# A change to a kernel

A Trainium2 kernel in raw Bass. Each change is traced through the code before it is run; then its result is given, and at the end why.

## The inputs

From the reference program:

~~~python
D_MODEL = 1024
BATCH = 1
SEQ = 512
DEPTH = 1
CHUNK = 64
N_PREV_CHUNKS = 8
BAND_CHUNKS = N_PREV_CHUNKS + 1
N_HEADS = 16
HEAD_DIM = 64
D_ATTN = N_HEADS * HEAD_DIM
D_CONV = D_MODEL
CONV_WIDTH = 3
MAX_REL = 256
D_FF = 4 * D_MODEL
N_BRANCHES = 2
EPS = 1e-6
NEG_INF = -1e30
DEPTH_2 = 2
F32 = jnp.float32
N_MIXERS = 4
GRID_W = 64
MEM_LEN = 256
NORM_EPS = 1e-6
ATT_HEADS = 16
ATT_KV_HEADS = 4
ATT_HEAD_DIM = D_MODEL // ATT_HEADS
ATT_Q_W = ATT_HEADS * ATT_HEAD_DIM
ATT_KV_W = ATT_KV_HEADS * ATT_HEAD_DIM
ROPE_THETA = 10000.0
WINDOW = 128
ATT_BLOCK = 128
NA_ROWS_MAX = 8
NA_COLS = 16
NA_QCOLS = 16
NA_KCOLS = NA_QCOLS + NA_COLS
X_HEADS = 4
X_HEAD_DIM = 128
X_W = X_HEADS * X_HEAD_DIM
HG_KEY_DIM = 128
HG_HEADS = D_MODEL // HG_KEY_DIM
HG_VAL_DIM = D_MODEL // HG_HEADS
HG_W = HG_HEADS * HG_KEY_DIM
HG_CHUNK = 16
SSM_INNER = 2 * D_MODEL
SSM_HEAD_DIM = 64
SSM_HEADS = SSM_INNER // SSM_HEAD_DIM
SSM_GROUPS = 8
SSM_HEADS_PER_GROUP = SSM_HEADS // SSM_GROUPS
def setup_inputs(seed=0):
    out = dict(first_inputs(seed))
    for name, value in second_inputs(seed + 1).items():
        if name != "x":
            out[name + "_2"] = value
    return out
def setup_inputs(seed=0):
    import zlib
    import numpy as np
    out = dict(_drawn_inputs(seed))
    spreads = {}
    factors = {'q_norm_g': 8.0,
     'k_norm_g': 8.0,
     'conv_b': 4.901,
     'b_gate': 8.0,
     'mem_norm_g_2': 4.602,
     'a_sink_2': 8.0,
     'b_lb_logits_2': 60.632,
     'ffn_conv_b_2': 4.283,
     'b_norm_g_2': 8.0}
    for name, (base, spread) in spreads.items():
        noise = np.random.default_rng([zlib.crc32(name.encode()), seed]).standard_normal(out[name].shape)
        drawn = base * np.exp(spread * noise) if base else spread * noise
        out[name] = jnp.asarray(drawn.astype(out[name].dtype))
    for name, factor in factors.items():
        out[name] = (out[name] * factor).astype(out[name].dtype)
    return out
~~~

## The kernel

This version passes the check below. Parts that the changes do not touch are left out, as marked.

~~~python
import itertools
from contextlib import ExitStack
import numpy as np
import concourse.bass as bass
from concourse import mybir
F32 = mybir.dt.float32
F32R = mybir.dt.float32r
ALU = mybir.AluOpType
ACT = mybir.ActivationFunctionType
P = 128
T = 512
D = 1024
DT = D // P
BLOCKS = T // P
# ... lines 15 to 17 left out
RING = 6
SLOT_TILES = 8
BANKS = 4
# ... lines 21 to 24 left out
P_BUFS = 2 * (LOOK + 1)
# ... lines 26 to 28 left out
X_HEADS = 4
FF2 = 2816 // P
HG_HEADS, HG_CHUNK = 8, 16
CHUNKS = T // HG_CHUNK
# ... lines 33 to 69 left out
        self.name, self.cbs, self.kt = name, cbs, kt
        self.first_slot, self.first_cb, self.prev = first_slot, first_cb, prev
        self.slots = cbs * kt // SLOT_TILES
        self.lead = name in LEAD
# ... lines 74 to 80 left out
def place_accumulators(stages, names):
    last, turn = {}, 0
    for name in names:
        st = stages[name]
        st.banks, st.before = [], []
# ... lines 86 to 93 left out
class Order:
    def __init__(self, eng, own):
        self.eng, self.own, self.count, self.last = eng, own, {}, None
    def wait(self):
        if self.last is not None:
            self.eng.wait_ge(*self.last)
    def __call__(self, ins, sem=None):
        sem = self.own if sem is None else sem
        ins.then_inc(sem, 1)
        self.count[sem] = self.count.get(sem, 0) + 1
        self.last = (sem, self.count[sem])
# ... lines 105 to 109 left out
        self.first, self.tiles, self.second = first, tiles, second
    def __getitem__(self, index):
        _, k, cols = index
        return self.first[:, k, cols] if k < self.tiles else self.second[:, k - self.tiles, cols]
class Unit:
    def __init__(self, q, k, width, bias, scale, sink, v, out_part, out_cols, last, dst, heads_bias=None):
        self.q, self.k, self.width, self.bias, self.scale, self.sink = q, k, width, bias, scale, sink
        self.v, self.out_part, self.out_cols, self.last, self.dst = v, out_part, out_cols, last, dst
        self.heads_bias = heads_bias
def build(nc, stream, x_in, mem_in, consts_in, rope_in, params_in, masks_in, ext_in, out):
# ... lines 120 to 122 left out
    for name, cbs, kt in STAGES:
# ... lines 124 to 129 left out
    with ExitStack() as ctx:
        def sem(name):
            return ctx.enter_context(nc.semaphore(name))
        KB = 1024
# ... lines 134 to 136 left out
        w_raw = sb("w_raw", [RING, D], 0)
        w_lo = sb("w_lo", [RING, SLOT_TILES, P], 0, F32R)
        w_hi = sb("w_hi", [RING, SLOT_TILES, P], 24 * KB, F32R)
        x_res = sb("x_res", [DT, T], 48 * KB)
        h_hi = sb("h_hi", [DT, T], 64 * KB, F32R)
        h_lo = sb("h_lo", [DT, T], 80 * KB, F32R)
# ... lines 143 to 148 left out
        small = {}
        for name, n in [("zero", 1), ("k_g8", 1), ("half_gate_b", 16), ("lower", 16), ("one_less", 16), ("less_one", 16), ("eps_d", 1), ("eps_q", 1),
# ... lines 151 to 158 left out
        rope = sb("rope", [2, T], at)
        ffn_tmp = sb("ffn_tmp", [2, T], at)
        at += 4 * KB
        rstd_in = sb("rstd_in", [T], at)
        at += 2 * KB
        arena = at
        assert base + arena + 96 * KB <= nc.sbuf_usable_end, (base + arena + 96 * KB, nc.sbuf_usable_end)
# ... lines 166 to 171 stand in the diff
        qk = ar("qk", [2 * DT, T], 0)
        v_tok1 = ar("v_tok1", [BLOCKS, D], 32)
        o_all = ar("o_all", [DT, T], 0)
        o_lo1 = ar("o_lo1", [DT, T], 0, F32R)
        o_hi1 = ar("o_hi1", [DT, T], 32, F32R)
        y_conv = ar("y_conv", [DT, T], 48)
        y_lo = ar("y_lo", [DT, T], 48, F32R)
# ... lines 179 to 189 left out
        up_hi, up_lo = Joined(x0_hi, 1, h_hi[:, 1:, :]), Joined(x0_lo, 1, h_lo[:, 1:, :])
# ... lines 191 to 194 left out
        o_lo2 = ar("o_lo2", [12, T], 0, F32R)
# ... lines 196 to 204 left out
        hid_hi = ar("hid_hi", [FF2, T], 0, F32R)
        hid_lo = ar("hid_lo", [FF2, T], 44, F32R)
# ... lines 207 to 222 left out
        def const(name, n=P):
            c = CONST_COLS[name]
            return consts[:, c:c + n]
# ... lines 226 to 228 left out
        acc = [ctx.enter_context(nc.psum_tensor(f"acc{i}", [P, T], F32)) for i in range(BANKS)]
        ps_s = [ctx.enter_context(nc.psum_tensor(f"ps_s{i}", [P, T], F32)) for i in range(2)]
        ps_t = ctx.enter_context(nc.psum_tensor("ps_t", [P, T], F32))
        ps_o = ctx.enter_context(nc.psum_tensor("ps_o", [P, T], F32))
# ... lines 233 to 238 left out
        loaded = [sem(f"loaded{i}") for i in range(RING)]
# ... lines 240 to 242 left out
        split_made = sem("split_made")
# ... lines 244 to 247 left out
        banks = [*acc, *ps_s, ps_o]
# ... lines 249 to 252 left out
        h_ready = sem("h_ready")
        x_hi_made = sem("x_hi_made")
# ... lines 255 to 261 left out
        o_ready = sem("o_ready")
        y_ready = sem("y_ready")
        m_ready = sem("m_ready")
        u_ready = sem("u_ready")
        hid_ready = sem("hid_ready")
        x_ready = sem("x_ready")
        sq_ready = sem("sq_ready")
# ... lines 269 to 274 stand in the diff
        hid_made = sem("hid_made")
        hid_hi_made = sem("hid_hi_made")
# ... lines 277 to 283 stand in the diff
        vt_done = sem("vt_done")
        v_ready = sem("v_ready")
        rope_rot = sem("rope_rot")
        rope_done = sem("rope_done")
        s_ready = sem("s_ready")
        s_used = sem("s_used")
        p_ready = sem("p_ready")
# ... lines 291 to 324 left out
        for pair in range(HEADS // 2):
            for t, parity in itertools.product(range(BLOCKS), range(2)):
                h, off = 2 * pair + parity, HEAD_DIM * parity
                cols, last = slice(t * P, (t + 1) * P), parity == 1 and t == BLOCKS - 1
# ... lines 329 to 341 left out
        for layer in range(2):
            for h in range(X_HEADS):
                for t in range(BLOCKS):
                    units_x[layer].append(Unit(
# ... lines 346 to 348 left out
                        dst=o2[:, h + (0 if layer else DT), :]))
# ... lines 350 to 375 left out
        def _(sp):
            sp.dma_start(w_raw[:, 0, :], stream[0]).then_inc(loaded[0], 16)
            for i, part in enumerate(map(slice, X_CUTS[:-1], X_CUTS[1:])):
                sp.dma_start(x_res[:, part, :], x_in[:, part, :]).then_inc(x_loaded[i], 16)
# ... lines 380 to 384 left out
            with sp.Fori(1, n_slots // RING, 1) as it:
                for s in range(RING):
                    sp.wait_ge(slot_done, it * RING + (s + 1 - RING))
                    sp.dma_start(w_raw[:, s, :], stream[bass.ds(it * RING + s, 1)].rearrange("a p n -> p (a n)"))\
                        .then_inc(loaded[s], 16)
            for i in range(0, DT, 2):
                sp.wait_ge(x_ready, 3 * DT + i + 2)
                sp.dma_start(out[:, i:i + 2, :], x_res[:, i:i + 2, :]).then_inc(stored, 16)
            sp.wait_ge(stored, 16 * DT // 2)
        @block.gpsimd
        def _(pool):
            def split(slot):
                s = slot % RING
                pool.wait_ge(loaded[s], 16 * (slot // RING + 1))
# ... lines 399 to 403 left out
                nc.gpsimd.tensor_tensor(lo, raw, f32(hi), ALU.subtract).then_inc(split_made, 1)
            nc.gpsimd.memset(small["zero"][:], 0.0).then_inc(zero_made, 1)
# ... lines 406 to 416 left out
        def _(pe):
            n = {"sq": 0, "y": 0, "rms": 0, "v": 0, "unit": 0, "o": 0, "copied": 0, "h": 0, "x": 0}
            t_free = []
            def out_free():
                if n["copied"]:
                    pe.wait_ge(o_copied, n["copied"])
                if n["o"]:
                    pe.wait_ge(o_taken, n["o"])
# ... lines 425 to 428 left out
            def three_passes(st, ps, s, t, x_hi, x_lo, k, cols):
                hi, lo = w_hi[:, s, t, :], w_lo[:, s, t, :]
                nc.tensor.matmul(ps, hi, x_hi[:, k, 0:cols], start=(k == 0), stop=False)
                nc.tensor.matmul(ps, hi, x_lo[:, k, 0:cols], start=False, stop=False)
                mm = nc.tensor.matmul(ps, lo, x_hi[:, k, 0:cols], start=False, stop=(k == st.kt - 1))
                if t == SLOT_TILES - 1:
                    mm.then_inc(slot_done, 1)
            def bank_free(st, c):
                if st.before[c] is not None:
                    before, i = st.before[c]
                    pe.wait_ge(before.free, i + 1)
                elif st.name == "conv":
                    pe.wait_ge(stages["v1"].free, c + 1)
                elif c == BANKS:
                    pe.wait_ge(s_used, n["unit"])
                    out_free()
            def products(st, c, x_hi, x_lo, ready=None):
                bank_free(st, c)
                for k in range(st.kt):
                    tile = c * st.kt + k
                    if tile % SLOT_TILES == 0:
                        pe.wait_ge(split_made, st.first_slot + tile // SLOT_TILES + 1)
                    if ready is not None:
                        ready(k)
                    three_passes(st, banks[st.banks[c]][:], (st.first_slot + tile // SLOT_TILES) % RING,
                                 tile % SLOT_TILES, x_hi, x_lo, k, T)
            def lead_step(st, k, x_hi, x_lo, cols=T):
                for c in range(BANKS):
                    tile = k * BANKS + c
                    if k == 0:
                        bank_free(st, c)
                    if tile % SLOT_TILES == 0:
# ... lines 461 to 470 stand in the diff
                for tile in range(first, end):
                    c, k = divmod(tile, st.kt)
                    if k == 0:
                        bank_free(st, c)
                    if tile % SLOT_TILES == 0:
                        pe.wait_ge(split_made, st.first_slot + tile // SLOT_TILES + 1)
                    three_passes(st, banks[st.banks[c]][:, 0:cols], (st.first_slot + tile // SLOT_TILES) % RING,
                                 tile % SLOT_TILES, x_hi, x_lo, k, cols)
            def block_at(st, c, x_hi, x_lo):
                block_tiles(st, c * st.kt, (c + 1) * st.kt, x_hi, x_lo)
            def looped(st, body, x_hi, x_lo, ready=None, then=None):
                if st.lead:
                    lead(st, x_hi, x_lo, ready, then)
                else:
                    for j in range(body):
                        products(st, j, x_hi, x_lo, ready if j == 0 else None)
                for c in range(body, st.cbs):
                    block_at(st, c, x_hi, x_lo)
            def waits_for(sem_, first):
                return lambda k: pe.wait_ge(sem_, first + k + 1)
            def sum_square(i, tiles, ones, cols=T, sq=square):
                if i == 0:
                    n["rms"] += 1
                    take_t(rms_ready, n["rms"])
                pe.wait_ge(sq_ready, n["sq"] + 1)
                nc.tensor.matmul(ps_t[:, 0:cols], ones, sq[:, n["sq"] % sq.shape[1], 0:cols],
                                 start=(i == 0), stop=(i == tiles - 1)).then_inc(sq_used, 1)
                n["sq"] += 1
            def input_norm(k):
                for i in [k] if k < 5 else range(5, DT) if k == 5 else []:
                    sum_square(i, DT, const("ones"))
            def summed_norm():
# ... lines 503 to 509 stand in the diff
                    summed_norm()
            def transpose_v(st, c, src, blocks=BLOCKS):
                n["v"] += 1
                take_t(v_ready, n["v"])
                pe.wait_ge(st.free, c + 1)
                for b in range(blocks):
                    mm = nc.tensor.transpose(ps_t[:, b * P:(b + 1) * P], src[:, b * P:(b + 1) * P], const("ident"))
                mm.then_inc(vt_done, 1)
            def rotate(st, i):
                take_t(rope_done, i + 1)
                pe.wait_ge(st.free, i + 1)
                src = q_win[:, i, :] if i < DT else k_win[:, i - DT, :]
                nc.tensor.matmul(ps_t[:], const("rot"), src, start=True, stop=True).then_inc(rope_rot, 1)
            def scores(units, j):
# ... lines 524 to 529 left out
                for b in range(blocks):
                    cols = slice(b * P, (b + 1) * P)
                    for i, u in enumerate(pair):
                        mm = nc.tensor.matmul(ps_s[i][:, cols], u.q, u.k[:, cols], start=True, stop=True)
                        if b == blocks - 1:
                            mm.then_inc(s_ready, 1)
            def attention(units, p, p_t, also, begun=0):
                u0 = n["unit"]
                def turn(i):
# ... lines 539 to 541 left out
                    src = p[:, (u0 + i) % P_BUFS, :]
                    for b in range(u.width // P):
                        mm = nc.tensor.transpose(ps_t[:, b * P:(b + 1) * P], src[:, b * P:(b + 1) * P], const("ident"))
                    mm.then_inc(pt_made, 1)
                def weigh(j):
# ... lines 547 to 553 left out
                    for b, i in order if rows < P else sorted(order, key=lambda at: at[1]):
                        u = pair[i]
                        mm = nc.tensor.matmul(ps_o[u.out_part:u.out_part + rows, u.out_cols[0]:u.out_cols[1]], u.v[b],
                                              p_t[:, (u0 + 2 * j + i) % 2, b * P:(b + 1) * P],
                                              start=(b == 0), stop=(b == blocks - 1))
                        if b == blocks - 1:
                            mm.then_inc(pv_done, 1)
# ... lines 561 to 574 left out
            def tokens(g, x_hi, x_lo, ready, then):
                st = stages[TOKENS[g]]
                for s in range(st.slots):
                    slot = st.first_slot + s
                    pe.wait_ge(split_made, slot + 1)
                    for b in range(BLOCKS):
# ... lines 581 to 583 left out
                        for half in range(2):
# ... lines 585 to 592 left out
                            mm = nc.tensor.matmul(out_, x_hi[:, k, cols], lo, start=False, stop=(k == st.kt - 1))
                        if b == BLOCKS - 1:
                            mm.then_inc(slot_done, 1)
                        elif s == st.slots - 1:
                            mm.then_inc(tok_made, 1)
                        then(s * BLOCKS + b)
            def first_sums(at):
# ... lines 600 to 603 left out
                if at == 13:
                    take_t(rms_tok_made, 1)
                    pe.wait_ge(rms_ready, 1)
                    for b in range(BLOCKS):
                        mm = nc.tensor.transpose(ps_t[:, b * P:(b + 1) * P], rms[:, b * P:(b + 1) * P], const("ident"))
                    mm.then_inc(rms_turned, 1)
            def turn_tokens(g, at):
                if at in (2, 4, 6, 8):
# ... lines 612 to 615 left out
                    for c in range(BANKS):
                        cols = slice(c * P, (c + 1) * P)
                        mm = nc.tensor.transpose(ps_t[:, cols], qk_tok[:, i % 2, cols], const("ident"))
                    mm.then_inc(qk_turned, 1)
# ... lines 620 to 624 left out
            tokens(0, h_hi, h_lo, waits_for(h_ready, 0), first_sums)
            n["h"] += DT
            for g in range(1, 5):
                tokens(g, h_hi, h_lo, None, lambda at, g=g: turn_tokens(g - 1, at))
            tokens(5, h_hi, h_lo, None, first_scores)
            conv_st = stages["conv"]
            attention(units1, probs, probs_t, {
                i: [lambda i=i: block_tiles(conv_st, CONV_TILES * i, CONV_TILES * (i + 1), h_hi, h_lo)] for i in range(len(units1))}, LOOK)
            looped(stages["gate"], 4, h_hi, h_lo)
            st = stages["proj"]
            for c in range(st.cbs):
                if c % 2 == 0:
                    products(st, c, o_hi1, o_lo1, ready=waits_for(o_ready, 0) if c == 0 else None)
                else:
                    products(st, c, y_hi, y_lo, ready=waits_for(y_ready, 0) if c == 1 else None)
            looped(stages["out"], 4, h_hi, h_lo, ready=waits_for(m_ready, 0))
            for half in range(2):
# ... lines 642 to 679 stand in the diff
            plan = lagged(XQ_FIRST, BANKS, 10)
            for c in range(BANKS, XQ_FIRST):
                block_at(st, c, h_hi, h_lo)
                for i in plan[c]:
                    rotate(st, i)
                if 11 <= c <= 12:
                    transpose_v(st, c - 1, v_feat[:, (c - 1) % 2, :])
            pe.wait_ge(rope_ready, 10)
            mem_st = stages["memkv"]
            def mem_sums():
                for i in range(DT):
                    sum_square(i, DT, const("ones"), MEM, mem)
            def mem_lead(k):
                pe.wait_ge(h_ready, 3 * DT + k + 1)
                lead_step(mem_st, k, h_hi, h_lo, MEM)
            also = {i: [] for i in range(len(units_win) + len(units_x[0]))}
            first_xq, end_xq = XQ_FIRST * DT, st.cbs * DT
            for i, a in enumerate(range(first_xq, end_xq, XQ_TILES)):
                also[i].append(lambda a=a: block_tiles(st, a, min(a + XQ_TILES, end_xq), h_hi, h_lo))
# ... lines 699 to 701 left out
            for c in range(BANKS, mem_st.cbs):
                if c % 8 >= 4:
                    also[mem_turn(c) + 1].append(lambda c=c: transpose_v(mem_st, c, normed[:, c % 2, :], MEM // P))
            for i in range(MEM_UNITS):
                first, end = BANKS * DT + mem_cut[i], BANKS * DT + mem_cut[i + 1]
                also[MEM_FIRST + i].append(lambda first=first, end=end: block_tiles(mem_st, first, end, h_hi, h_lo, MEM))
            def mem_ready():
                pe.wait_ge(stages["a_in"].free, stages["a_in"].cbs)
                pe.wait_ge(mem_st.free, mem_st.cbs)
            also[X_FIRST - 2 * LOOK - 1].append(mem_ready)
            out_st = stages["a_out"]
            def out_lead(k):
                pe.wait_ge(o_ready, DT + k + 1)
                lead_step(out_st, k, o_hi2, o_lo2)
            for k, turn_ in enumerate(A_OUT_TURNS):
                also[X_FIRST + turn_].append(lambda k=k: out_lead(k))
            n["h"] += DT
            attention(units_win + units_x[0], probs2, probs2_t, also)
            st = out_st
            for k in range(len(A_OUT_TURNS), st.kt):
                out_lead(k)
# ... lines 723 to 729 stand in the diff
                    first = (X_HEADS + 5 * h) * DT
                    block_tiles(st, first + HEAD_TILES[j], first + HEAD_TILES[j + 1], h_hi, h_lo)
                else:
                    out_lead(2 * j)
                    out_lead(2 * j + 1)
            def out_lead(k):
                pe.wait_ge(o_ready, DT + 12 + k + 1)
                lead_step(stages["b_out"], k, o_hi3, o_lo2)
            first = X_HEADS * DT
            block_tiles(st, first, first + B_IN_TILES, h_hi, h_lo)
            pe.wait_ge(st.free, X_HEADS)
            attention(units_x[1], probs2, probs2_t, {
                i: [lambda a=a: block_tiles(st, first + a, first + min(a + B_IN_TILES, 5 * DT), h_hi, h_lo)]
                for i, a in enumerate(range(B_IN_TILES, 5 * DT, B_IN_TILES))})
            def head_scores(h, part):
                pe.wait_ge(hg_k[min(part, 1)], h + 1)
                qd, key, rest = (hg_qd_f, hg_qd_b), (hg_grow_f, hg_grow_b), hg_in[h % 2][:, 2:4, :]
                def own(d, bank, at):
                    for b in range(BLOCKS):
                        mm = nc.tensor.matmul(bank[:, at + b * P:at + (b + 1) * P], key[d][:, b * P:(b + 1) * P],
                                              qd[d][:, b * P:(b + 1) * P], start=True, stop=True)
                    return mm
                def level(d, i, bank, at):
                    half = HG_CHUNK << i
                    for b in range(BLOCKS):
# ... lines 755 to 760 left out
                        mm = nc.tensor.matmul(bank[:, at + b * P // 2:at + (b + 1) * P // 2], k_, q_, start=True, stop=True)
                    return mm
                if part == 0:
# ... lines 764 to 769 left out
                    mm = level(0, 1, ps_s[1], T // 2)
                else:
                    pe.wait_ge(hg_s, 3 * h + part)
                    if part == 1:
# ... lines 774 to 776 left out
                        mm = level(1, 1, ps_s[1], T // 2)
                    else:
                        mm = own(1, ps_s[0], 0)
                mm.then_inc(hg_st, 1)
            def head_keys(h, d):
                take_t(hg_ke, 2 * h + d + 1)
                for b in range(BLOCKS):
                    mm = nc.tensor.transpose(ps_t[:, b * P:(b + 1) * P], hg_block_k[d][:, b * P:(b + 1) * P], const("ident"))
                mm.then_inc(hg_ket, 1)
            def head_updates(h, d):
# ... lines 787 to 790 left out
                for b in range(BLOCKS - 1):
                    src = b + d
                    mm = nc.tensor.matmul(bank[:, b * P:(b + 1) * P], [hg_ke_f, hg_ke_b][d][:, src, :], hg_v[:, src, :],
                                          start=True, stop=True)
                mm.then_inc(hg_u, 1)
            def head_sum(h):
                take_t(hg_log, h + 1)
                pe.wait_ge(sq_ready, n["sq"] + 1)
                nc.tensor.matmul(ps_t[:], const("ones"), ffn_tmp[:, 0, :], start=True, stop=True).then_inc(sq_used, 1)
                n["sq"] += 1
            def head_out(h):
                pe.wait_ge(hg_chain, h + 1)
                out_free()
                for b in range(BLOCKS):
# ... lines 805 to 810 left out
                    for i, (left, right) in enumerate(parts):
                        mm = nc.tensor.matmul(ps_o[:, cols], left, right, start=(i == 0), stop=(i == len(parts) - 1))
                mm.then_inc(hg_o, 1)
# ... lines 814 to 847 left out
        def _(act):
            n = {"sq": 0, "y": 0, "rms": 0, "unit": 0, "rstd": 0, "x": 0, "next": 0}
            def squared(src, cols=T, sq=square):
                bufs = sq.shape[1]
                if n["sq"] >= bufs:
                    act.wait_ge(sq_used, n["sq"] - bufs + 1)
                nc.scalar.activation(sq[:, n["sq"] % bufs, 0:cols], src, ACT.Square).then_inc(sq_ready, 1)
                n["sq"] += 1
            def post_norm(st, sq=square):
                for i in range(DT):
# ... lines 858 to 864 stand in the diff
                    else:
                        act.wait_ge(slot_done, st.made(i))
                        src = banks[st.banks[i]][:]
                    nc.scalar.activation(sq[:, i % 2, :], src, ACT.Square).then_inc(y_sq, 1)
                n["y"] += 1
                root(n["y"], 1.0 / D, small["eps_d"][:], BLOCKS, summed=y_sum)
            def root(sums, scale, eps, cols=T, dst=rms, summed=sq_used):
                act.wait_ge(summed, sums)
                if n["rms"]:
                    act.wait_ge(rms_used, n["rms"])
                nc.scalar.activation(dst[:, 0:cols], ps_t[:, 0:cols], ACT.Sqrt, scale=scale, bias=eps).then_inc(rms_ready, 1)
# ... lines 876 to 885 stand in the diff
            def attention(units, p, p_t, also, between=None):
                u0 = n["unit"]
                def exps(i):
                    if i >= len(units):
                        return
                    u, b = units[i], (u0 + i) % P_BUFS
# ... lines 892 to 895 left out
                    if u.sink is not None:
                        nc.scalar.activation(small["sink_exp"][:, b:b + 1], u.sink[0], ACT.Exp,
                                             bias=small["neg_max"][:, b:b + 1]).then_inc(sink_ready, 1)
                    if u.last:
                        load_bias(i + 1)
                        load_bias(i + 2)
                def take(i):
# ... lines 903 to 906 left out
                    nc.scalar.activation(p_t[:, b, 0:u.width], ps_t[:, 0:u.width], ACT.Copy).then_inc(pt_ready, 1)
                def load_bias(i):
                    if i >= len(units) or units[i].heads_bias is None or not units[i].heads_bias[1]:
# ... lines 910 to 920 left out
                def out_of(j):
                    if units[2 * j + 1].last:
                        act.wait_ge(pv_done, u0 + 2 * j + 2)
                        nc.scalar.activation(units[2 * j + 1].dst, ps_o[:], ACT.Copy).then_inc(o_copied, 1)
# ... lines 925 to 937 left out
            for part, (first, end) in enumerate(zip(X_CUTS[:-1], X_CUTS[1:])):
# ... lines 939 to 941 left out
                for i in range(first, end):
                    nc.scalar.activation(h_hi[:, i, :], x_res[:, i, :], ACT.Copy, scale=param("norm1_g", i)).then_inc(x_hi_made, 1)
                    squared(x_res[:, i, :])
            root(DT, 1.0 / D, small["eps_d"][:])
            def tok_squares(i):
# ... lines 947 to 949 left out
                nc.scalar.activation(square[:, i % 2, :], token_bank[i][:], ACT.Square).then_inc(tok_square, 1)
# ... lines 951 to 966 left out
            for g in range(4):
                first = BLOCKS * g
# ... lines 969 to 984 left out
            for i in range(DT):
# ... lines 986 to 988 left out
                x_square(i)
# ... lines 990 to 992 left out
            for i in range(2 * HALF):
                t_ = u_tmp[:, i % 2, :]
                act.wait_ge(stages[f"up{i // HALF}"].free, i % HALF + 1)
                nc.scalar.activation(t_, t_, ACT.Square).then_inc(u_squared, 1)
# ... lines 997 to 1003 left out
            def gelus(layer):
                for i in range(FF2):
                    act.wait_ge(conv_ready, layer * FF2 + i + 1)
                    t_ = ffn_tmp[:, i % 2, :]
                    nc.scalar.activation(t_, t_, ACT.Gelu_apprx_tanh).then_inc(gelu_ready, 1)
                    act.wait_ge(hid_made, layer * FF2 + i + 1)
                    nc.scalar.activation(hid_hi[:, i, :], t_, ACT.Copy).then_inc(hid_hi_made, 1)
            def next_input(gain, summed=True):
                first = DT * n["next"]
                n["next"] += 1
                for i in range(DT):
# ... lines 1015 to 1021 stand in the diff
                    x_root()
                else:
                    root(n["sq"], 1.0 / D, small["eps_d"][:])
            for i in range(DT):
                act.wait_ge(stages["down1"].free, i + 1)
                x_half(i, lambda i: param("norm_g", i))
                x_square(i)
            x_root()
            def mem_squares(tiles):
                for i in tiles:
                    act.wait_ge(h_ready, 3 * DT + i + 1)
                    squared(mem[:, i, :], MEM, mem)
            also = {MEM_INPUT + 1 + i // 2: lambda i=i: mem_squares([i, i + 1]) for i in range(0, DT, 2)}
            also[MEM_SUMS] = lambda: root(n["sq"], 1.0 / D, small["eps_d"][:], MEM)
            attention(units_win + units_x[0], probs2, probs2_t, also)
            post_norm(stages["a_out"])
            next_input(lambda i: param("norm_g", 16 + i))
            gelus(0)
            post_norm(stages["ffn_out0"], sq=ffn_tmp)
# ... lines 1041 to 1044 left out
            def head_act(h, j, func, done):
                if 0 <= h < HG_HEADS:
                    act.wait_ge(st.free, X_HEADS + 5 * h + j + 1)
                    t_ = hg_in[h % 2][:, j, :]
                    nc.scalar.activation(t_, t_, func).then_inc(done, 1)
# ... lines 1050 to 1057 left out
            def head_root():
                act.wait_ge(sq_used, n["sq"])
                if n["rstd"]:
                    act.wait_ge(hg_normed, n["rstd"])
                nc.scalar.activation(ffn_tmp[:, 1, :], ps_t[:], ACT.Ln, scale=1.0 / P, bias=small["eps_v"][:]).then_inc(hg_log, 1)
                n["rstd"] += 1
                act.wait_ge(hg_log, n["rstd"])
                nc.scalar.activation(ffn_tmp[:, 1, :], ffn_tmp[:, 1, :], ACT.Exp, scale=-0.5).then_inc(hg_rstd, 1)
            def head_keys(h, d):
# ... lines 1067 to 1069 left out
                nc.scalar.activation([hg_ke_f, hg_ke_b][d][:].rearrange("p b n -> p (b n)"), ps_t[:], ACT.Copy).then_inc(hg_ke, 1)
# ... lines 1071 to 1080 left out
            def head_rest(h, d):
                act.wait_ge(hg_rest, 2 * h + d + 1)
                end, near, rest = (end_f, end_b)[d][:, 1:CHUNKS + 1], (near_f, near_b)[d][:], hg_in[h % 2][:, 2 + d, :]
                nc.scalar.activation(small["decay_" + "fb"[d]][:], end, ACT.Exp)
                nc.scalar.activation(near, near, ACT.Exp)
                nc.scalar.activation(rest, rest, ACT.Exp).then_inc(hg_rest_exp, 1)
# ... lines 1087 to 1089 left out
            for h in range(HG_HEADS):
                for d in range(2):
                    i = 8 * d + h
                    f_ = hg_in[h % 2][:, 2 + d, :]
                    act.wait_ge(hg_key[d], h + 1)
                    nc.scalar.activation(f_, f_, ACT.Ln, scale=small["one_less"][:, i:i + 1],
                                         bias=small["lower"][:, i:i + 1]).then_inc(hg_ln, 1)
                for d, (qd, grow) in enumerate([(hg_qd_f, hg_grow_f), (hg_qd_b, hg_grow_b)]):
                    act.wait_ge(hg_cum, 2 * h + d + 1)
                    b_ = hg_in[h % 2][:, 2 + d, :]
# ... lines 1100 to 1110 stand in the diff
                head_in(h + 1)
                head_keys(h, 1)
                head_forget(h + 1)
            head_square(HG_HEADS - 1)
            head_root()
            post_norm(stages["b_out"])
            next_input(lambda i: param("norm_g", 48 + i))
            gelus(1)
            post_norm(stages["ffn_out1"], sq=ffn_tmp)
        @block.vector
        def _(dve):
            step = Order(dve, dve_own)
            n = {"y": 0, "rms": 0, "v": 0, "unit": 0, "sink": 0, "o": 0, "x": 0, "x_hi": DT}
            def split(src, hi, lo, sem_, gain=None):
                step.wait()
                if gain is None:
                    step(nc.vector.tensor_copy(hi, src))
                    step.wait()
                    step(nc.vector.tensor_tensor(lo, src, f32(hi), ALU.subtract), sem_)
                else:
                    step(nc.vector.tensor_scalar(hi, src, gain, None, ALU.mult))
                    step.wait()
                    step(nc.vector.scalar_tensor_tensor(lo, src, gain, f32(hi), ALU.mult, ALU.subtract), sem_)
            def invert_rms(dst, src=rms, cols=T):
                n["rms"] += 1
                dve.wait_ge(rms_ready, n["rms"])
                step.wait()
                step(nc.vector.reciprocal(dst[:, 0:cols], src[:, 0:cols]), rms_used)
            def layer_input(src, gain, cols=T, tiles=range(DT)):
                for i in tiles:
                    split(src[:, i, 0:cols], h_hi[:, i, 0:cols], h_lo[:, i, 0:cols], h_ready, gain(i))
            def x_rest(i, gain, dst=None, part=None):
                n["x_hi"] += 1
                dve.wait_ge(x_hi_made, n["x_hi"])
                step.wait()
                step(nc.vector.scalar_tensor_tensor(h_lo[:, i, :] if dst is None else dst, x_res[:, i, :], gain(i),
                                                    f32(h_hi[:, i, :] if part is None else part), ALU.mult, ALU.subtract), h_ready)
            def x_sum(i):
# ... lines 1149 to 1166 stand in the diff
                    step(nc.vector.scalar_tensor_tensor(normed[:, i % 2, :], y_all[:, i, :], gain(i), ps_o[:], ALU.mult, ALU.mult),
                         o_taken if i == DT - 1 else None)
                def rest(i):
                    if next_gain is not None:
                        x_rest(i, next_gain)
                scaled_y(0)
                for i in range(DT):
                    step.wait()
                    step(nc.vector.tensor_tensor(x_res[:, i, :], x_res[:, i, :], normed[:, i % 2, :], ALU.add), x_ready)
# ... lines 1176 to 1189 stand in the diff
                        dve.wait_ge(y_sq, DT * n["y"] + i)
                        step.wait()
                        if i == 1:
# ... lines 1193 to 1198 stand in the diff
                dve.wait_ge(slot_done, st.made(c))
                step.wait()
                src, by = banks[st.banks[c]][:, 0:cols], rstd_in[:, 0:cols]
                if factor is None:
                    step(nc.vector.tensor_tensor(dst, src, by, ALU.mult), st.free)
                else:
                    step(nc.vector.scalar_tensor_tensor(dst, src, factor, by, ALU.mult, ALU.mult), st.free)
# ... lines 1206 to 1209 left out
            def tok_v(dst):
# ... lines 1211 to 1213 left out
                blocks = dst.shape[1]
                step(nc.vector.tensor_copy(dst, ps_t[:, 0:blocks * P].rearrange("p (b n) -> p b n", n=P)), v_ready)
            def attention(units, p, also):
                u0 = n["unit"]
                def top(i):
                    u, b = units[i], (u0 + i) % P_BUFS
                    dve.wait_ge(s_ready, u0 + i + 1)
                    if u.heads_bias is not None and u.heads_bias[1]:
# ... lines 1222 to 1226 left out
                    step(nc.vector.tensor_tensor_reduce(p[:, b, 0:u.width], ps_s[(u0 + i) % 2][:, 0:u.width], u.bias, -u.scale,
                                                        3e38 if u.sink is None else u.sink[1], ALU.add, ALU.min,
# ... lines 1229 to 1266 left out
            for part, (first, end) in enumerate(zip(X_CUTS[:-1], X_CUTS[1:])):
                dve.wait_ge(x_loaded[part], 16)
                for i in range(first, end):
                    dve.wait_ge(x_hi_made, i + 1)
# ... lines 1271 to 1321 left out
            for g in range(4):
                first = BLOCKS * g
# ... lines 1324 to 1423 left out
            def conv_mlp(layer, next_gain, summed=True):
# ... lines 1425 to 1437 left out
                def hidden(i):
                    up, t_ = hid_tmp[:, i, :], ffn_tmp[:, i % 2, :]
                    scaled(st, 2 * i + 1, up)
                    dve.wait_ge(gelu_ready, layer * FF2 + i + 1)
                    step.wait()
                    step(nc.vector.tensor_tensor(t_, up, t_, ALU.mult), hid_made)
                def hidden_rest(i):
                    dve.wait_ge(hid_hi_made, layer * FF2 + i + 1)
# ... lines 1446 to 1465 left out
            for c in range(XQ_FIRST):
# ... lines 1467 to 1473 left out
                for i in plan.get(c, []):
                    dst = q_win[:, i, :] if i < DT else k_win[:, i - DT, :]
# ... lines 1476 to 1487 left out
            def mem_block(c):
                layer, j = divmod(c, 8)
# ... lines 1490 to 1493 left out
            def mem_tokens(c):
                layer, j = divmod(c, 8)
# ... lines 1496 to 1540 left out
            def head_states(h):
                for d, state in enumerate([hg_state_f, hg_state_b]):
# ... lines 1543 to 1545 left out
                    for i in range(BLOCKS - 1):
                        b = BLOCKS - 2 - i if d else i
                        done = hg_chain if d and i == BLOCKS - 2 else None
# ... lines 1549 to 1589 left out
            def decayed(dst, src, d, side, level, half, done=None):
                by = near_of(d, side, level)
                if half is None:
                    src, dst, by = by_chunk(src), by_chunk(dst), by.unsqueeze(2).to_broadcast([P, CHUNKS, HG_CHUNK])
                else:
                    m = 2 << level
                    pick = lambda ap: ap.rearrange("p (s x c t) -> p s x c t", x=2, c=m, t=HG_CHUNK)[:, :, half]
                    src = pick(src)
                    dst = pick(dst) if side else dst.rearrange("p (s c t) -> p s c t", c=m, t=HG_CHUNK)
# ... lines 1599 to 1620 left out
            def head_scores(h, part):
                dve.wait_ge(hg_st, 3 * h + part + 1)
                into = [hg_s_f, hg_s_b]
                def keep(d, level, bank, at, done=None):
                    m = MASK_COLS["fb"[d] + str(level)]
                    mask = masks[:, m:m + (P if level == 0 else P // 2)]
                    if level == 0:
                        dst = into[d][:]
                        dims = [P, BLOCKS, P]
                        src = bank[:, at:at + T].rearrange("p (b n) -> p b n", n=P)
                        mask = mask.unsqueeze(1).to_broadcast(dims)
                    else:
                        half = HG_CHUNK << (level - 1)
                        spans = P // half // 2
                        dst = into[d][:].rearrange("p b (s x t) -> p b s x t", x=2, t=half)[:, :, :, 1 - d, :]
                        src = bank[:, at:at + T // 2].rearrange("p (b s t) -> p b s t", b=BLOCKS, t=half)
# ... lines 1637 to 1726 left out
def layout(a):
# ... lines 1728 to 1735 left out
    cols = np.concatenate([np.arange(h * HEAD_DIM, (h + 1) * HEAD_DIM) for h in perm])
# ... lines 1737 to 1748 left out
    tiles = np.concatenate([np.asarray(o).reshape(-1, P, P) for o in order])
    at = 0
    for name, cbs, kt in STAGES:
        if name in LEAD:
            lead = tiles[at:at + BANKS * kt]
# ... lines 1754 to 1777 left out
~~~

## The check

Each version is built for the chip and then run in the instruction-level simulator with its race detector on. The run must end, and the outputs must be finite and agree with the reference within bounds. A version can fail by a data race, a semaphore race, a deadlock, NaN or inf, wrong values, a read of memory that it has not written, or a refusal by the build. The simulator fills memory that was never written with NaN and refuses most reads of bytes that still belong to an earlier tile.

## Change 1, to the kernel above

~~~diff
--- before.py
+++ after.py
@@ -166,6 +166,7 @@
         def ar(name, shape, kb, dtype=F32):
             return sb(name, shape, arena + int(kb * KB), dtype)
         square = ar("square", [2, T], 70)
+        x_squares = ar("x_squares", [DT, T], 0)
         rms = ar("rms", [T], 74)
         rstd = ar("rstd", [T], 56)
         normed = ar("normed", [2, T], 76)
@@ -269,6 +270,7 @@
         sq_used = sem("sq_used")
         x_sq = sem("x_sq")
         x_sq_used = sem("x_sq_used")
+        x_total = sem("x_total")
         x_summed = sem("x_summed")
         u_squared = sem("u_squared")
         u_hi_made = sem("u_hi_made")
@@ -277,7 +279,6 @@
         y_sq = sem("y_sq")
         y_sq_used = sem("y_sq_used")
         y_sum = sem("y_sum")
-        y_diag = sem("y_diag")
         y_rstd = sem("y_rstd")
         rms_ready = sem("rms_ready")
         rms_used = sem("rms_used")
@@ -461,10 +462,25 @@
                         pe.wait_ge(split_made, st.first_slot + tile // SLOT_TILES + 1)
                     three_passes(st, banks[st.banks[c]][:, 0:cols], (st.first_slot + tile // SLOT_TILES) % RING,
                                  tile % SLOT_TILES, x_hi, x_lo, k, cols)
-            def lead(st, x_hi, x_lo, ready, then=None):
+            def lead_first(st, x_hi, x_lo, halves, ready):
+                pe.wait_ge(split_made, st.first_slot + 1)
+                pe.wait_ge(x_hi_made, DT * halves + 1)
+                s = st.first_slot % RING
+                for c in range(BANKS):
+                    bank_free(st, c)
+                    ps = banks[st.banks[c]][:]
+                    nc.tensor.matmul(ps, w_hi[:, s, c, :], x_hi[:, 0, :], start=True, stop=False)
+                    nc.tensor.matmul(ps, w_lo[:, s, c, :], x_hi[:, 0, :], start=False, stop=False)
+                ready(0)
+                for c in range(BANKS):
+                    nc.tensor.matmul(banks[st.banks[c]][:], w_hi[:, s, c, :], x_lo[:, 0, :], start=False, stop=False)
+            def lead(st, x_hi, x_lo, ready, then=None, halves=None):
                 for k in range(st.kt):
-                    ready(k)
-                    lead_step(st, k, x_hi, x_lo)
+                    if k == 0 and halves is not None:
+                        lead_first(st, x_hi, x_lo, halves, ready)
+                    else:
+                        ready(k)
+                        lead_step(st, k, x_hi, x_lo)
                     if then is not None:
                         then(k)
             def block_tiles(st, first, end, x_hi, x_lo, cols=T):
@@ -503,7 +519,7 @@
                 n["rms"] += 1
                 n["x"] += 1
                 take_t(rms_ready, n["rms"])
-                pe.wait_ge(x_sq_used, DT * n["x"])
+                pe.wait_ge(x_total, n["x"])
                 nc.tensor.matmul(ps_t[:], const("ones"), rstd_in[:], start=True, stop=True).then_inc(x_summed, 1)
             def early_norm(k):
                 if k == 3:
@@ -642,38 +658,51 @@
                 looped(stages[f"up{half}"], 4, up_hi, up_lo, ready=waits_for(h_ready, n["h"]), then=early_norm)
                 looped(stages[f"down{half}"], 4, u_hi, u_lo, ready=waits_for(u_ready, half * HALF))
             n["h"] += DT
-            def post_norm():
+            def square_sums(src, last):
+                for b in range(BLOCKS):
+                    mm = nc.tensor.matmul(ps_t[:, b:b + 1], src[:, b * P:(b + 1) * P], const("ones")[:, 0:1],
+                                          start=False, stop=last and b == BLOCKS - 1)
+                return mm
+            def last_block(st, x_hi, x_lo, sq):
+                tiles = st.cbs * st.kt
+                block_tiles(st, tiles - st.kt, tiles - 3, x_hi, x_lo)
                 n["rms"] += 1
                 n["y"] += 1
                 take_t(rms_ready, n["rms"])
-                pe.wait_ge(y_sq_used, DT * n["y"])
+                pe.wait_ge(y_sq_used, (DT - 1) * n["y"])
+                nc.tensor.matmul(ps_t[:, 0:BLOCKS], const("ones"), small["zero"][:].to_broadcast([P, BLOCKS]), start=True, stop=False)
+                square_sums(rstd_in, False)
+                block_tiles(st, tiles - 3, tiles, x_hi, x_lo)
+                pe.wait_ge(y_sq, DT * n["y"])
+                square_sums(sq[:, (DT - 1) % 2, :], True).then_inc(y_sum, 1)
+                out_free()
+                pe.wait_ge(rms_used, n["rms"])
                 for b in range(BLOCKS):
-                    mm = nc.tensor.matmul(ps_t[:, b:b + 1], rstd_in[:, b * P:(b + 1) * P], const("ones")[:, 0:1],
+                    mm = nc.tensor.matmul(ps_o[:, b * P:(b + 1) * P], rstd[:, b:b + 1].to_broadcast([P, P]), const("ident"),
                                           start=True, stop=True)
-                mm.then_inc(y_sum, 1)
-                out_free()
-                pe.wait_ge(y_diag, n["y"])
-                nc.tensor.matmul(ps_o[:], const("ones"), normed[:, 1, :], start=True, stop=True).then_inc(y_rstd, 1)
+                mm.then_inc(y_rstd, 1)
                 n["o"] += 1
             def conv_mlp(layer):
                 st = stages[f"ffn_in{layer}"]
-                lead(st, h_hi, h_lo, waits_for(h_ready, n["h"]))
-                for c in range(BANKS, st.cbs):
+                lead(st, h_hi, h_lo, waits_for(h_ready, n["h"]), halves=2 + 2 * layer)
+                block_at(st, BANKS, h_hi, h_lo)
+                block_tiles(st, (BANKS + 1) * DT, (BANKS + 1) * DT + DT // 2, h_hi, h_lo)
+                summed_norm()
+                block_tiles(st, (BANKS + 1) * DT + DT // 2, (BANKS + 2) * DT, h_hi, h_lo)
+                for c in range(BANKS + 2, st.cbs):
                     block_at(st, c, h_hi, h_lo)
-                    if c == BANKS:
-                        summed_norm()
                 n["h"] += DT
                 st = stages[f"ffn_out{layer}"]
-                for c in range(st.cbs):
+                for c in range(st.cbs - 1):
                     if c == 0:
                         products(st, 0, hid_hi, hid_lo, ready=waits_for(hid_ready, layer * FF2))
                     else:
                         block_at(st, c, hid_hi, hid_lo)
-                post_norm()
+                last_block(st, hid_hi, hid_lo, ffn_tmp)
             def mixer_out(st, x_hi):
-                for c in range(BANKS, st.cbs):
+                for c in range(BANKS, st.cbs - 1):
                     block_at(st, c, x_hi, o_lo2)
-                post_norm()
+                last_block(st, x_hi, o_lo2, square)
             st = stages["a_in"]
             lead(st, h_hi, h_lo, waits_for(h_ready, n["h"]), early_norm)
             n["h"] += DT
@@ -723,7 +752,7 @@
             mixer_out(st, o_hi2)
             conv_mlp(0)
             st = stages["b_in"]
-            lead(st, h_hi, h_lo, waits_for(h_ready, n["h"]), input_norm)
+            lead(st, h_hi, h_lo, waits_for(h_ready, n["h"]), input_norm, halves=3)
             n["h"] += DT
             def head_in(h, j):
                 if h < HG_HEADS:
@@ -858,7 +887,7 @@
                     if i < 2:
                         act.wait_ge(sq_used, n["sq"])
                     else:
-                        act.wait_ge(y_sq_used, DT * n["y"] + i - 1)
+                        act.wait_ge(y_sq_used, (DT - 1) * n["y"] + i - 1)
                     if i < DT - 1:
                         act.wait_ge(st.free, i + 1)
                         src = y_all[:, i, :]
@@ -876,10 +905,12 @@
                 n["rms"] += 1
             def x_half(i, gain, dst=None):
                 nc.scalar.activation(h_hi[:, i, :] if dst is None else dst, x_res[:, i, :], ACT.Copy, scale=gain(i)).then_inc(x_hi_made, 1)
-            def x_square(i):
-                if n["x"] >= 2:
-                    act.wait_ge(x_sq_used, n["x"] - 1)
-                nc.scalar.activation(square[:, n["x"] % 2, :], x_res[:, i, :], ACT.Square).then_inc(x_sq, 1)
+            def x_square(i, dst=None):
+                if dst is None:
+                    if i >= 2:
+                        act.wait_ge(x_sq_used, (DT - 1) * (n["x"] // DT) + i - 1)
+                    dst = square[:, i % 2, :]
+                nc.scalar.activation(dst, x_res[:, i, :], ACT.Square).then_inc(x_sq, 1)
                 n["x"] += 1
             def x_root():
                 root(n["x"] // DT, 1.0 / D, small["eps_d"][:], summed=x_summed)
@@ -1015,7 +1046,7 @@
                     act.wait_ge(x_ready, first + i + 1)
                     x_half(i, gain)
                     if summed:
-                        x_square(i)
+                        x_square(i, x_squares[:, i, :])
                     else:
                         squared(x_res[:, i, :])
                 if summed:
@@ -1100,11 +1131,11 @@
                     nc.scalar.activation(qd[:], b_, ACT.Exp).then_inc(hg_exp, 1)
                     nc.scalar.activation(grow[:], b_, ACT.Exp, scale=-1.0).then_inc(hg_exp, 1)
                 head_rest(h, 0)
+                head_rest(h, 1)
                 if h:
                     head_square(h - 1)
                 act.wait_ge(vt_done, v0 + h + 1)
                 nc.scalar.activation(hg_v[:].rearrange("p b n -> p (b n)"), ps_t[:], ACT.Copy).then_inc(v_ready, 1)
-                head_rest(h, 1)
                 if h:
                     head_root()
                 head_keys(h, 0)
@@ -1149,18 +1180,24 @@
                 n["x"] += 1
                 dve.wait_ge(x_sq, n["x"])
                 step.wait()
+                done = x_sq_used if i < DT - 1 else x_total
                 if i == 0:
-                    step(nc.vector.tensor_copy(rstd_in[:], square[:, 0, :]), x_sq_used)
+                    step(nc.vector.tensor_copy(rstd_in[:], square[:, 0, :]), done)
                 else:
-                    step(nc.vector.tensor_tensor(rstd_in[:], rstd_in[:], square[:, i % 2, :], ALU.add), x_sq_used)
+                    step(nc.vector.tensor_tensor(rstd_in[:], rstd_in[:], square[:, i % 2, :], ALU.add), done)
+            def x_sums():
+                for i in range(1, DT):
+                    dve.wait_ge(x_sq, n["x"] + i + 1)
+                    step.wait()
+                    first = x_squares[:, 0, :] if i == 1 else rstd_in[:]
+                    step(nc.vector.tensor_tensor(rstd_in[:], first, x_squares[:, i, :], ALU.add), x_total if i == DT - 1 else None)
+                n["x"] += DT
             def add_norm(gain, next_gain=None, summed=True):
                 n["y"] += 1
-                invert_rms(rstd, cols=BLOCKS)
-                step.wait()
-                dims = [P, BLOCKS, P]
-                step(nc.vector.tensor_tensor(normed[:, 1, :].rearrange("p (b n) -> p b n", n=P),
-                                             const("ident").unsqueeze(1).to_broadcast(dims),
-                                             rstd[:, 0:BLOCKS].unsqueeze(2).to_broadcast(dims), ALU.mult), y_diag)
+                n["rms"] += 1
+                dve.wait_ge(rms_ready, n["rms"])
+                step.wait()
+                step(nc.vector.reciprocal(rstd[:, 0:BLOCKS], rms[:, 0:BLOCKS]), rms_used)
                 dve.wait_ge(y_rstd, n["y"])
                 def scaled_y(i):
                     step.wait()
@@ -1176,14 +1213,14 @@
                     if i < DT - 1:
                         scaled_y(i + 1)
                     rest(i)
-                    if next_gain is not None and summed:
-                        x_sum(i)
+                if next_gain is not None and summed:
+                    x_sums()
             def take(st, c, dst):
                 dve.wait_ge(slot_done, st.made(c))
                 step.wait()
                 step(nc.vector.tensor_copy(dst, banks[st.banks[c]][:]), st.free)
             def take_y(st, sq):
-                for i in range(DT + 1):
+                for i in range(DT):
                     if i < DT - 1:
                         take(st, i, y_all[:, i, :])
                     if i:
@@ -1193,6 +1230,7 @@
                             step(nc.vector.tensor_copy(rstd_in[:], sq[:, 0, :]), y_sq_used)
                         else:
                             step(nc.vector.tensor_tensor(rstd_in[:], rstd_in[:], sq[:, (i - 1) % 2, :], ALU.add), y_sq_used)
+                dve.wait_ge(y_sq, DT * (n["y"] + 1))
                 take(st, DT - 1, y_all[:, DT - 1, :])
             def scaled(st, c, dst, factor=None):
                 cols = dst.shape[-1]
~~~

### Trace

1. The diff, hunk by hunk.
- `x_squares` [DT, T] F32, 16 KiB at arena 0. New semaphore `x_total`; `y_diag` removed.
- PE: `lead_first` runs hi and lo weights against `x_hi[:, 0]` behind `x_hi_made`, then `x_lo` behind `ready(0)`. `lead` gains `halves`.
- PE: `summed_norm` waits on `x_total`.
- PE: `post_norm` becomes `square_sums` and `last_block`. `ps_t[:, 0:4]` accumulates; `ps_o` is built from a broadcast `rstd` and the identity.
- PE: `conv_mlp` uses `halves=2 + 2 * layer` and calls `summed_norm` half a block later. `mixer_out` ends in `last_block`. `b_in` uses `halves=3`.
- ACT: `y_sq_used` and `x_sq_used` count seven per round. `next_input` squares go to `x_squares`. `head_rest(h, 1)` moves earlier.
- DVE: `x_sum` ends on `x_total`; new `x_sums`; `add_norm` writes only `rstd` before its `y_rstd` wait; `take_y` has one trip fewer and a `y_sq` wait.

2. Does `x_squares` overwrite live bytes? It covers arena 0 to 16 KiB, shared with `o_lo2` and `hid_hi`. ACT writes it after `act.wait_ge(x_ready, first + i + 1)`. DVE raises `x_ready` in `add_norm` after `dve.wait_ge(y_rstd, n["y"])`, and PE raises `y_rstd` after every matmul of the output stage. The Trainium skill says matmuls complete in program order, so reads of `o_lo2` are finished. `y_all` cannot lie at arena 0, since its tiles are filled while `o_lo2` or `hid_hi` is still being read. Later, `hid_hi[:, 0]` is written behind `hid_made`, which DVE raises after `x_sums`. This closes.

3. Do the x sums count correctly? In `x_sum`, i = 0 to 6 raise `x_sq_used` and i = 7 raises `x_total`. ACT in round 0 waits for 1 at i = 2, 3 at i = 4 and 6 at i = 7; in round 1 it waits for 7 + 1 at i = 2. At i = 0 of round 1 slot 0 was last read by tile 6, and `x_root` of round 0 already waited on `x_summed`, behind `x_total`. In `x_sums`, i = 1 waits for `n["x"] + 2`, so tiles 0 and 1 are both present; i = 7 waits for `n["x"] + 8` and raises `x_total` once. The rounds using `x_squares` raise no `x_sq_used`, and the printed plain `x_square(i)` calls all come before them. This closes.

4. Do the y sums count correctly? `take_y` consumes squares 0 to 6, so 7 increments per stage; PE waits for `(DT - 1) * n["y"]`, 7 the first time. ACT at i = 7 waits for 6 before rewriting slot 1, whose reader was tile 5, the sixth sum. PE reads square 7 after `y_sq` reaches 8. DVE takes bank tile 7 after that same value, so ACT's read and DVE's read of the bank do not meet. The early wait needs only tiles 0 to 6, issued already, so there is no cycle.

5. Is the accumulation in `ps_t` sound? The zero matmul has start=True over four columns; its output is [128, 4] from `const("ones")` and a [P, 4] broadcast. Later start=False products add onto columns 0 to 3, because no second start clears the bank. Interleaved `block_tiles` use other banks. The Trainium skill states that the zero region is one bank, so this closes. Who orders `small["zero"]`, memset by Pool, before PE reads it? The waits on `zero_made` are left out. Step-0 operands stay within one partition row; the Trainium skill states no bar on them for a matmul.

6. Is `rstd` safe as stationary operand? DVE writes it with `rms_used`, and PE has `pe.wait_ge(rms_used, n["rms"])`. Product b gives out[m, n] = rstd[n, b], the per-token row on every partition. `rstd` lies inside `hid_lo`, but the write follows `rms_ready`, which follows `y_sum` and all hidden products. This closes.

7. Does the `x_hi_made` threshold in `lead_first` name the right round? The first round is printed: eight increments with `norm1_g`, and DVE starts at `"x_hi": DT`. The a_in input round is printed too: `x_half(i, lambda i: param("norm_g", i))` after `down1`, eight more. Between them stands the `up` input, read through `Joined(x0_hi, 1, h_hi[:, 1:, :])`. `x_half` has a `dst` argument and `x_rest` has `dst` and `part`; no printed caller uses them, and a separate tile 0 is what `x0_hi` and `x0_lo` need. The loop around lines 986 to 988, also ending in `x_square(i)`, is where that round stands, its body partly left out. `x_rest` always does `dve.wait_ge(x_hi_made, n["x_hi"])`, so use of it there needs increments there.

8. Count for layer 0. Initial 8, `up` 8, a_in 8 give 24 before `next_input` after a_out. Its tile 0 raises the count to 25. `lead_first` with halves = 2 waits for 17, reached while the a_in input was made. Even a single increment in the `up` round gives 8 + 1 + 8 = 17 beforehand. The same shift holds later: b_in needs 33 and waits for 25, layer 1 needs 41 and waits for 33.

9. Does another wait hold PE back? After the `y_rstd` matmuls PE meets `split_made` for weights, the stale threshold, and `bank_free`. The printed `bank_free` waits for earlier bank releases, not for the new input; the a_out banks are released by `take_y`, before `add_norm`. `ready(0)`, waiting for `h_ready`, comes only after eight matmuls have read `x_hi[:, 0, :]`. Meanwhile ACT writes `h_hi[:, 0, :]` only after `x_ready`, which needs `y_rstd`, the scaling and the add on DVE. So PE's read and ACT's write of that tile are unordered. The guard does not work.

10. Does moving `head_rest(h, 1)` close a cycle? It waits for `hg_rest` 2h + 2 before the copy that raises `v_ready`. The DVE lines raising `hg_rest` are left out, so nothing is charged. The later `summed_norm` position only delays a wait.

11. The x and y counts, the PSUM group and the reuse of arena 0 hold. The `halves` values fall one round short by the count of step 8, with the middle round inferred from `x0_hi` and the `dst` arguments. The first meeting is in `conv_mlp(0)`, where PE reads `h_hi[:, 0]` against ACT's write. The race detector is expected to report it before wrong values are compared.

Verdict before the run: it fails with a data race (chance of passing: 22 in 100).

### Result

The version read memory that it had not written, or went out of bounds.

~~~text
RuntimeError: Attempt to read data for sbuf tensor h_hi_53 (id: 10) accessed memory that's potentially conflicting with
  - y_all_126 (line 136, 
~~~

## Trying a fix

Steps 8 and 9 found it: the stale `x_hi_made` thresholds. The message's `h_hi_53` is the tile that `lead_first` reads too early; `y_all_126` likely still owns those bytes. The message is cut after line 136. All three `halves` values need one round more.

~~~diff
--- before.py
+++ after.py
@@ -685,5 +685,5 @@
             def conv_mlp(layer):
                 st = stages[f"ffn_in{layer}"]
-                lead(st, h_hi, h_lo, waits_for(h_ready, n["h"]), halves=2 + 2 * layer)
+                lead(st, h_hi, h_lo, waits_for(h_ready, n["h"]), halves=3 + 2 * layer)
                 block_at(st, BANKS, h_hi, h_lo)
                 block_tiles(st, (BANKS + 1) * DT, (BANKS + 1) * DT + DT // 2, h_hi, h_lo)
@@ -753,5 +753,5 @@
             conv_mlp(0)
             st = stages["b_in"]
-            lead(st, h_hi, h_lo, waits_for(h_ready, n["h"]), input_norm, halves=3)
+            lead(st, h_hi, h_lo, waits_for(h_ready, n["h"]), input_norm, halves=4)
             n["h"] += DT
             def head_in(h, j):
~~~

The waits become 25, 33 and 41, each reached by ACT's write of tile 0 in the round being read. The memory input likely adds nothing, since `layer_input` splits it on DVE. If the left-out `up` round raises fewer than eight, a wait asks too much of that tile and may deadlock. A hidden fault in `ps_t`, `zero` or the moved `head_rest` could still show, but the counts checked in the trace make passing likely. Chance of passing: 83 in 100.

The patched version passed the check.

The run confirms that both `halves` hunks together pass, and the check reported no further fault behind the first; the patched version was not run on a chip. The patch cures the fault, and `lead_first` keeps its early weight-half products. Neither hunk was tested alone. A pass fits eight increments in the left-out `up` round but does not count them. "All three `halves` values" are the three calls; two source lines carry them.

## Why change 1 failed

The rule that decides the case: a wait for at least a count on a semaphore that is never reset holds only if the count lies above everything raised before the intended event. It follows from the waits and increments in the code.

Before the change `lead` called `ready(k)` before every `lead_step`, so no product read a tile of the input before `h_ready`. DVE raises that after its own wait on `x_hi_made`.

A chip is exposed too: by the code nothing orders the PE read after the ACT write, and PE could multiply stale y values. That was not run.

The trace in hindsight. Steps 8 and 9 reached the cause with the right numbers: 17 against 25, 25 against 33, 33 against 41. The wrong step is the last: "The race detector is expected to report it before wrong values are compared." Step 9 never asked what the tile's bytes held at that moment, though the check refuses most reads of bytes that still belong to an earlier tile. The printed order shows PE arriving early: after `rms_used` only four small matmuls precede `lead_first`, apart from weight and bank waits, while ACT's write needs `y_rstd`, a scaling and an add on DVE. So the premature read is the likely first event, and ownership had to be weighed against the race. Step 2 placed `y_all` only away from arena 0 and did not consider `h_hi`, which is likely idle while the output stage fills `y_all`. The message settles that overlap. The patched version's pass supports the count of step 8, whose middle round was an inference.

To carry over. When a change splits a ready wait and adds a threshold on a cumulative semaphore, count every earlier round of increments up to the intended one. If the threshold is stale, also ask which named tensor last wrote those bytes before choosing between a race and a stale read.
